# Reworked start-up of the hybrid conv decode kernel: PE warm-up, interleaved first three projection units, piecewise loading of x and states, piecewise sums of squares

A Trainium2 kernel in Tile, reviewed for correctness before it was run.

## The reference

~~~python
import jax, jax.numpy as jnp
from jax import lax
import numpy as np
D_MODEL = 2048
BATCH = 1
SEQ = 256
DEPTH = 1
DEC_BATCH = 8
DEC_SEQ = 8
PAST_LEN = 2048
PAGE_SIZE = 128
D_A = D_MODEL
D_B = D_MODEL
CONV_A_WIDTH = 3
CONV_B_WIDTH = 31
D_FF = ((8 * D_MODEL // 3 + 255) // 256) * 256
RMS_EPS = 1e-6
LN_EPS = 1e-5
IN_SPLITS = [D_A, 2 * D_A, 3 * D_A, 3 * D_A + D_B, 3 * D_A + 2 * D_B, 3 * D_A + 2 * D_B + D_MODEL]
N_IN = 3 * D_A + 2 * D_B + 2 * D_MODEL
kernel_name = "hybrid_shortconv_conformerconv_decode_step"
def _rmsnorm(x, g):
    xf = x.astype(jnp.float32)
    y = xf * lax.rsqrt(jnp.mean(xf * xf, axis=-1, keepdims=True) + RMS_EPS)
    return (y * g.astype(jnp.float32)).astype(x.dtype)
def _layernorm(x, g, b):
    xf = x.astype(jnp.float32)
    mu = jnp.mean(xf, axis=-1, keepdims=True)
    xc = xf - mu
    var = jnp.mean(xc * xc, axis=-1, keepdims=True)
    y = xc * lax.rsqrt(var + LN_EPS) * g.astype(jnp.float32) + b.astype(jnp.float32)
    return y.astype(x.dtype)
def _causal_depthwise(x, buf, w):
    width, ch = w.shape
    xp = jnp.concatenate([buf.astype(x.dtype), x], axis=1)
    y = lax.conv_general_dilated(
        xp, w.astype(x.dtype)[:, None, :], window_strides=(1,), padding='VALID',
        dimension_numbers=('NWC', 'WIO', 'NWC'), feature_group_count=ch)
    return y, xp[:, xp.shape[1] - (width - 1):]
def _layer(x, buf_a, buf_b, norm_mix_g, w_in, conv_a_w, w_out_a, conv_b_w, conv_b_bias,
           ln_b_g, ln_b_b, w_out_b, w_o, norm_ffn_g, w_gate, w_up, w_down):
    h = _rmsnorm(x, norm_mix_g)
    proj = jnp.einsum('btd,dn->btn', h, w_in)
    b_a, c_a, v_a, glu_a, glu_b, gate_a, gate_b = jnp.split(proj, IN_SPLITS, axis=-1)
    conv_a, new_a = _causal_depthwise(c_a * v_a, buf_a, conv_a_w)
    y_a = jnp.einsum('btc,cd->btd', b_a * conv_a, w_out_a)
    u = glu_a * jax.nn.sigmoid(glu_b)
    conv_b, new_b = _causal_depthwise(u, buf_b, conv_b_w)
    z = jax.nn.silu(_layernorm(conv_b + conv_b_bias, ln_b_g, ln_b_b))
    y_b = jnp.einsum('btc,cd->btd', z, w_out_b)
    merged = jax.nn.sigmoid(gate_a) * y_a + jax.nn.sigmoid(gate_b) * y_b
    x = x + jnp.einsum('btd,de->bte', merged, w_o)
    h2 = _rmsnorm(x, norm_ffn_g)
    ff = jax.nn.silu(jnp.einsum('btd,df->btf', h2, w_gate)) * jnp.einsum('btd,df->btf', h2, w_up)
    x = x + jnp.einsum('btf,fd->btd', ff, w_down)
    return x, new_a, new_b
def setup_inputs(seed: int = 0) -> dict:
    key = jax.random.key(seed)
    ks = jax.random.split(key, 20)
    f32 = jnp.float32
    nrm = lambda k, shape, scale: jax.random.normal(k, shape, f32) * scale
    return {
        "x_prompt": nrm(ks[0], (BATCH, SEQ, D_MODEL), 1.0),
        "x_sample": nrm(ks[1], (DEC_BATCH, DEC_SEQ, D_MODEL), 1.0),
        "state_conv_a": nrm(ks[2], (DEPTH, DEC_BATCH, CONV_A_WIDTH - 1, D_A), 0.5),
        "state_conv_b": nrm(ks[3], (DEPTH, DEC_BATCH, CONV_B_WIDTH - 1, D_B), 0.5),
        "norm_mix_g": 1.0 + nrm(ks[4], (DEPTH, D_MODEL), 0.02),
        "w_in": nrm(ks[5], (DEPTH, D_MODEL, N_IN), D_MODEL ** -0.5),
        "conv_a_w": nrm(ks[6], (DEPTH, CONV_A_WIDTH, D_A), CONV_A_WIDTH ** -0.5),
        "w_out_a": nrm(ks[7], (DEPTH, D_A, D_MODEL), D_A ** -0.5),
        "conv_b_w": nrm(ks[8], (DEPTH, CONV_B_WIDTH, D_B), CONV_B_WIDTH ** -0.5),
        "conv_b_bias": nrm(ks[9], (DEPTH, D_B), 0.02),
        "ln_b_g": 1.0 + nrm(ks[10], (DEPTH, D_B), 0.02),
        "ln_b_b": nrm(ks[11], (DEPTH, D_B), 0.02),
        "w_out_b": nrm(ks[12], (DEPTH, D_B, D_MODEL), D_B ** -0.5),
        "w_o": nrm(ks[13], (DEPTH, D_MODEL, D_MODEL), D_MODEL ** -0.5),
        "norm_ffn_g": 1.0 + nrm(ks[14], (DEPTH, D_MODEL), 0.02),
        "w_gate": nrm(ks[15], (DEPTH, D_MODEL, D_FF), D_MODEL ** -0.5),
        "w_up": nrm(ks[16], (DEPTH, D_MODEL, D_FF), D_MODEL ** -0.5),
        "w_down": nrm(ks[17], (DEPTH, D_FF, D_MODEL), D_FF ** -0.5),
        "final_norm_g": 1.0 + nrm(ks[18], (D_MODEL,), 0.02),
    }
def reference(x_prompt, x_sample, state_conv_a, state_conv_b, norm_mix_g, w_in, conv_a_w, w_out_a,
              conv_b_w, conv_b_bias, ln_b_g, ln_b_b, w_out_b, w_o, norm_ffn_g, w_gate, w_up, w_down,
              final_norm_g):
    xp, xs = x_prompt, x_sample
    pa, pb, sa, sb = [], [], [], []
    for l in range(DEPTH):
        params = (norm_mix_g[l], w_in[l], conv_a_w[l], w_out_a[l], conv_b_w[l], conv_b_bias[l],
                  ln_b_g[l], ln_b_b[l], w_out_b[l], w_o[l], norm_ffn_g[l], w_gate[l], w_up[l], w_down[l])
        zero_a = jnp.zeros((xp.shape[0], CONV_A_WIDTH - 1, D_A), xp.dtype)
        zero_b = jnp.zeros((xp.shape[0], CONV_B_WIDTH - 1, D_B), xp.dtype)
        xp, na, nb = _layer(xp, zero_a, zero_b, *params)
        pa.append(na)
        pb.append(nb)
        xs, ma, mb = _layer(xs, state_conv_a[l], state_conv_b[l], *params)
        sa.append(ma)
        sb.append(mb)
    y_prompt = _rmsnorm(xp, final_norm_g)
    y_sample = _rmsnorm(xs, final_norm_g)
    return (y_prompt, y_sample, jnp.stack(pa), jnp.stack(pb), jnp.stack(sa), jnp.stack(sb))
_drawn_inputs = setup_inputs
def setup_inputs(seed=0):
    import zlib
    import numpy as np
    out = dict(_drawn_inputs(seed))
    spreads = {}
    factors = {'conv_b_bias': 4.284,
     'ln_b_g': 7.909,
     'ln_b_b': 8.0,
     'norm_ffn_g': 4.273,
     'final_norm_g': 2.845}
    for name, (base, spread) in spreads.items():
        noise = np.random.default_rng([zlib.crc32(name.encode()), seed]).standard_normal(out[name].shape)
        drawn = base * np.exp(spread * noise) if base else spread * noise
        out[name] = __import__('jax').numpy.asarray(drawn.astype(out[name].dtype))
    for name, factor in factors.items():
        out[name] = (out[name] * factor).astype(out[name].dtype)
    return out
~~~

## The kernel before

This version passed the check below.

~~~python
from contextlib import ExitStack
import concourse.bass as bass
import concourse.tile as tile
from concourse import mybir
from concourse.masks import make_identity
from concourse._compat import with_exitstack
F32 = mybir.dt.float32
F32R = mybir.dt.float32r
I32 = mybir.dt.int32
AF = mybir.ActivationFunctionType
ALU = mybir.AluOpType
PSUM = bass.MemoryType.PSUM
P = 128
D = 2048
NC = D // P
T = 320
TP = 256
SB, SS = 8, 8
TS = SB * SS
WA, WB = 3, 31
DFF = 5632
NF = DFF // P
RMS_EPS = 1e-6
LN_EPS = 1e-5
KP = 4
NB = 256
RAW_BUFS = 5
SPL_BUFS = 3
SLOTS = 100
DMA_AHEAD = 4
SPL_AHEAD = 2
@with_exitstack
def trunk_kernel(ctx: ExitStack, tc: tile.TileContext, a):
    nc = tc.nc
    ve, ac, te = nc.vector, nc.scalar, nc.tensor
    const = ctx.enter_context(tc.tile_pool(name="const", bufs=1))
    io = ctx.enter_context(tc.tile_pool(name="io", bufs=3))
    wp = ctx.enter_context(tc.tile_pool(name="wp", bufs=SPL_BUFS))
    cp = ctx.enter_context(tc.tile_pool(name="cp", bufs=SLOTS))
    sm = ctx.enter_context(tc.tile_pool(name="sm", bufs=1))
    ps_acc = ctx.enter_context(tc.tile_pool(name="ps_acc", bufs=6, space=PSUM))
    ps_t = ctx.enter_context(tc.tile_pool(name="ps_t", bufs=2, space=PSUM))
    uid = [0]
    def nm(s):
        uid[0] += 1
        return f"{s}_{uid[0]}"
    def slot(s, dt=F32, shape=(P, T)):
        return cp.tile(list(shape), dt, tag="c", name=nm(s))
    def iot(s, rows=P):
        return io.tile([rows, D], F32, tag="io", name=nm(s))
    def pst(s, shape=(P, 512)):
        return ps_t.tile(list(shape), F32, tag="t", name=nm(s))
    xv = [a["x_prompt"][0, 0:P], a["x_prompt"][0, P:TP], a["x_sample"].rearrange("b t d -> (b t) d")]
    blk = [(0, P), (P, P), (2 * P, TS)]
    HD = D // 2
    xt = [iot("xt") for _ in range(3)]
    def load_x(q):
        hs = slice(q * HD // 2, (q + 1) * HD // 2)
        for i in range(3):
            nc.sync.dma_start(out=xt[i][: blk[i][1], hs], in_=xv[i][:, hs])
    grow = const.tile([NC, P], F32, name="grow")
    nc.scalar.dma_start(out=grow, in_=a["norm_mix_g"].rearrange("o (c p) -> (o c) p", p=P))
    load_x(0)
    ident = const.tile([P, P], F32, name="ident")
    make_identity(nc, ident)
    ones = const.tile([P, P], F32, name="ones")
    nc.gpsimd.memset(ones, 1.0)
    warm = const.tile([P, 1], F32, name="warm")
    ac.activation(out=warm, in_=ones[:, 0:1], func=AF.Sigmoid)
    gmix = const.tile([P, NC], F32, name="gmix")
    pp = pst("pp")
    te.transpose(out=pp[:, 0:NC], in_=grow, identity=ident[:NC, :NC])
    ve.tensor_copy(out=gmix, in_=pp[:, 0:NC])
    prow = const.tile([P, 5, P], F32, name="prow")
    prm = const.tile([P, 5 * P], F32, name="prm")
    def load_params():
        r0 = 16
        for n, rows in (("norm_ffn_g", 16), ("conv_b_bias", 16), ("ln_b_g", 16), ("ln_b_b", 16)):
            nc.sync.dma_start(out=prow[r0 : r0 + rows, 0, :], in_=a[n].rearrange("o (c p) -> (o c) p", p=P))
            r0 += rows
        nc.sync.dma_start(out=prow[0:16, 0, :], in_=a["final_norm_g"].rearrange("(c p) -> c p", p=P))
        nc.sync.dma_start(out=prow[80:128, 0, :], in_=a["conv_a_w"].rearrange("o j (c p) -> (o j c) p", p=P))
        cbv = a["conv_b_w"].rearrange("o j (c p) -> (o j c) p", p=P)
        nc.sync.dma_start(out=prow[:, 1:4, :], in_=cbv[0:384].rearrange("(t q) p -> q t p", q=P))
        nc.sync.dma_start(out=prow[0:112, 4, :], in_=cbv[384:496])
        pp = pst("pp")
        for t in range(4):
            te.transpose(out=pp[:, t * P : (t + 1) * P], in_=prow[:, t, :], identity=ident)
        ve.tensor_copy(out=prm[:, 0:512], in_=pp)
        pp = pst("pp")
        te.transpose(out=pp[:, 0:112], in_=prow[0:112, 4, :], identity=ident[:112, :112])
        ve.tensor_copy(out=prm[:, 512:624], in_=pp[:, 0:112])
    def col(i):
        return prm[:, i : i + 1]
    g_mix = lambda c: gmix[:, c : c + 1]
    g_fin = lambda c: col(c)
    g_ffn = lambda c: col(16 + c)
    b_cb = lambda c: col(32 + c)
    g_ln = lambda c: col(48 + c)
    b_ln = lambda c: col(64 + c)
    w_ca = lambda j, c: col(80 + j * 16 + c)
    w_cb = lambda j, c: col(128 + j * 16 + c)
    pieces = []
    units = []
    def unit(w, n0, k0, nk, acts, post, nj=2):
        u = {"post": post, "acts": acts, "nk": nk, "nj": nj, "pieces": []}
        for k in range(0, nk, KP):
            q = {"w": w, "n0": n0, "k0": k0 + k, "ka": k, "n": min(KP, nk - k), "nb": nj * P}
            u["pieces"].append(len(pieces))
            pieces.append(q)
        units.append(u)
    nload = [0]
    last_load = [None]
    nsplit = [0]
    def load_to(i):
        while nload[0] <= min(i, len(pieces) - 1):
            q = pieces[nload[0]]
            n, nb = q["n"], q["nb"]
            r = wp.tile([P, KP, NB], F32, tag="raw", bufs=RAW_BUFS, name=nm("raw"))
            last_load[0] = nc.sync.dma_start(
                out=r[:, :n, :nb],
                in_=q["w"][q["k0"] * P : (q["k0"] + n) * P, q["n0"] : q["n0"] + nb].rearrange("(k p) n -> p k n", p=P),
            )
            q["raw"] = r
            nload[0] += 1
    def split_to(i):
        while nsplit[0] <= min(i, len(pieces) - 1):
            q = pieces[nsplit[0]]
            load_to(nsplit[0])
            n, nb = q["n"], q["nb"]
            h = wp.tile([P, KP, NB], F32R, tag="whi", name=nm("whi"))
            l = wp.tile([P, KP, NB], F32R, tag="wlo", name=nm("wlo"))
            step = 2 if nsplit[0] == 0 else n
            for k in range(0, n, step):
                ks = slice(k, k + step)
                ac.copy(out=h[:, ks, :nb], in_=q["raw"][:, ks, :nb])
                ve.tensor_tensor(out=l[:, ks, :nb], in0=q["raw"][:, ks, :nb], in1=h[:, ks, :nb].bitcast(F32), op=ALU.subtract)
            q["hi"], q["lo"] = h, l
            nsplit[0] += 1
    late = []
    def flush_late():
        for f in late:
            f()
        late.clear()
    bg = []
    credit = [0.0]
    def pump(us):
        credit[0] = min(credit[0], 0.0) + us
        while bg and credit[0] > 0:
            c, f = bg.pop(0)
            f()
            credit[0] -= c
    def drain():
        pump(1e9)
        credit[0] = 0.0
    def run(u, budget, pre=None, ahead=SPL_AHEAD):
        acc = [ps_acc.tile([P, 512], F32, tag="acc", name=nm("acc")) for _ in range(u["nj"])]
        hi, lo = u["acts"]()
        nk = u["nk"]
        def prod(q, k, j):
            kk = q["ka"] + k
            wh = q["hi"][:, k, j * P : (j + 1) * P]
            wl = q["lo"][:, k, j * P : (j + 1) * P]
            o = acc[j][:, :T]
            te.matmul(o, wh, hi[kk], start=(kk == 0), stop=False)
            te.matmul(o, wh, lo[kk], start=False, stop=False)
            te.matmul(o, wl, hi[kk], start=False, stop=(kk == nk - 1))
        for n, pi in enumerate(u["pieces"]):
            load_to(pi + DMA_AHEAD)
            if pre:
                pre(n)
            split_to(pi + ahead)
            q = pieces[pi]
            for k in range(q["n"]):
                for j in range(u["nj"]):
                    prod(q, k, j)
            if n == 0:
                flush_late()
            pump(budget)
        u["post"](acc)
    def hilo(val, s):
        h = slot(s + "h", F32R)
        l = slot(s + "l", F32R)
        ac.copy(out=h, in_=val)
        ve.tensor_tensor(out=l, in0=val, in1=h.bitcast(F32), op=ALU.subtract)
        return h, l
    def rsqrt(v, y, t, shape):
        s = tuple(slice(0, x) for x in shape)
        vv, yy, tt = v[s], y[s], t[s]
        ve.tensor_scalar(out=tt.bitcast(I32), in0=vv.bitcast(I32), scalar1=1, scalar2=None, op0=ALU.logical_shift_right)
        ve.tensor_scalar(
            out=yy.bitcast(I32), in0=tt.bitcast(I32), scalar1=-1.0, scalar2=float(0x5F3759DF), op0=ALU.mult, op1=ALU.add
        )
        for _ in range(3):
            ve.tensor_tensor(out=tt, in0=yy, in1=vv, op=ALU.mult)
            ve.scalar_tensor_tensor(out=tt, in0=tt, scalar=-0.5, in1=yy, op0=ALU.mult, op1=ALU.mult)
            ve.scalar_tensor_tensor(out=yy, in0=tt, scalar=1.5, in1=yy, op0=ALU.add, op1=ALU.mult)
    def csum(dst, src, c):
        if c == 0:
            ve.tensor_copy(out=dst, in_=src)
        else:
            ve.tensor_tensor(out=dst, in0=dst, in1=src, op=ALU.add)
    xs = tc.dram_tile([NC, P, T], F32, name="x_scratch")
    ss = sm.tile([P, 3], F32, name="ss")
    ss2 = sm.tile([P, 3], F32, name="ss2")
    rst = sm.tile([P, 3], F32, name="rst")
    rtmp = sm.tile([P, 3], F32, name="rtmp")
    rb = sm.tile([P, T], F32, name="rb")
    ve.memset(ss, 1.0)
    ve.memset(ss2, 1.0)
    xc = [None] * NC
    x_last = {}
    r_hi, r_lo = [None] * NC, [None] * NC
    h_hi, h_lo = [None] * NC, [None] * NC
    def x_chunk(c):
        px = ps_acc.tile([P, 512], F32, tag="acc", name=nm("px"))
        for i, (t0, n) in enumerate(blk):
            te.transpose(out=px[:, t0 : t0 + n], in_=xt[i][:n, c * P : (c + 1) * P], identity=ident[:n, :n])
        r_hi[c] = slot("rh", F32R)
        r_lo[c] = slot("rl", F32R)
        ac.activation(out=r_hi[c], in_=px[:, :T], func=AF.Copy, scale=g_mix(c))
        ve.scalar_tensor_tensor(
            out=r_lo[c], in0=px[:, :T], scalar=g_mix(c), in1=r_hi[c].bitcast(F32), op0=ALU.mult, op1=ALU.subtract
        )
        xc[c] = slot("xc")
        if c % 2:
            x_last["ve"] = ve.tensor_copy(out=xc[c], in_=px[:, :T]).ins
        else:
            x_last["ac"] = ac.copy(out=xc[c], in_=px[:, :T]).ins
    def x_stat():
        with tc.issue_after(x_last["ve"]), tc.issue_after(x_last["ac"]):
            x_squares()
    def x_squares():
        for i, (_, n) in enumerate(blk):
            j1 = wp.tile([P, HD], F32, tag="raw", bufs=RAW_BUFS, name=nm("junk"))
            j2 = wp.tile([P, HD], F32, tag="raw", bufs=RAW_BUFS, name=nm("junk"))
            ac.activation(out=j1[:n, :], in_=xt[i][:n, 0:HD], func=AF.Square, accum_out=ss[:n, i : i + 1])
            ve.scalar_tensor_tensor(
                out=j2[:n, :], in0=xt[i][:n, HD:D], scalar=1.0, in1=xt[i][:n, HD:D],
                op0=ALU.mult, op1=ALU.mult, accum_out=ss2[:n, i : i + 1],
            )
    def x_factor():
        ve.tensor_tensor(out=ss, in0=ss, in1=ss2, op=ALU.add)
        ve.tensor_scalar(out=ss, in0=ss, scalar1=1.0 / D, scalar2=RMS_EPS, op0=ALU.mult, op1=ALU.add)
        rsqrt(ss, rst, rtmp, (P, 3))
        rps = pst("rps")
        for i, (t0, n) in enumerate(blk):
            dg = slot("dg", shape=(P, P))
            ve.tensor_scalar(out=dg[:n, :n], in0=ident[:n, :n], scalar1=rst[:n, i : i + 1], scalar2=None, op0=ALU.mult)
            te.matmul(rps[:, t0 : t0 + n], ones[:n, :], dg[:n, :n], start=(i == 0), stop=(i == 2), skip_group_check=True)
        ve.tensor_copy(out=rb, in_=rps[:, :T])
    def x_norm(c):
        nc.sync.dma_start(out=xs[c], in_=xc[c])
        hr = slot("hr")
        ve.scalar_tensor_tensor(out=hr, in0=xc[c], scalar=g_mix(c), in1=rb, op0=ALU.mult, op1=ALU.mult)
        h_hi[c], h_lo[c] = hilo(hr, "h")
    acts_r = lambda: (r_hi, r_lo)
    acts_h = lambda: (h_hi, h_lo)
    lnacc = sm.tile([P, T], F32, name="lnacc")
    stb = []
    def load_states():
        sbv = a["state_conv_b"].rearrange("o b j d -> (o b j) d")
        for i in range(2):
            t = iot("stb", 120)
            nc.sync.dma_start(out=t, in_=sbv[i * 120 : (i + 1) * 120])
            stb.append(t)
    def states_through():
        with tc.issue_after(last_load[0].ins):
            nc.sync.dma_start(out=a["new_b_s"][0, :, 0 : WB - 1 - SS, :], in_=a["state_conv_b"][0, :, SS : WB - 1, :])
    w_in = a["w_in"][0]
    O_B, O_C, O_V, O_GA, O_GB, O_SA, O_SB = (i * D for i in range(7))
    cb = [None] * NC
    sg = {}
    ex = [None] * NC
    def conv_b_tasks(c, up, st):
        tasks = []
        win = []
        def first():
            w = iot("win")[:, : (T // SS) * 40].rearrange("p (g k) -> p g k", k=40)
            win.append(w)
            nc.gpsimd.memset(w[:, 0:4, 0:32], 0.0)
            ub = up.rearrange("p (g t) -> p g t", t=SS)
            for i in range(5):
                g0 = 4 - i
                g1 = T // SS if i == 4 else TP // SS
                ac.copy(out=w[:, g0:g1, 8 * i : 8 * i + 8], in_=ub[:, 0 : g1 - g0, :])
            ac.copy(out=w[:, TP // SS :, 2:32], in_=st)
            cb[c] = slot("cb")
            ac.activation(out=cb[c], in_=up, func=AF.Identity, scale=w_cb(WB - 1, c), bias=b_cb(c))
        def tap(j):
            o = cb[c].rearrange("p (g t) -> p g t", t=SS)
            ve.scalar_tensor_tensor(out=o, in0=win[0][:, :, j + 2 : j + 10], scalar=w_cb(j, c), in1=o, op0=ALU.mult, op1=ALU.add)
        tasks.append((0.1, first))
        for j in range(WB - 2, -1, -1):
            tasks.append((0.42, lambda j=j: tap(j)))
        tasks.append((0.4, lambda: csum(lnacc, cb[c], c)))
        return tasks
    def post_gb(b, raw):
        def f(acc):
            if b == 0:
                x_stat()
                x_factor()
                load_states()
                load_state_a()
                load_params()
            for j in range(2):
                s = slot("sg")
                if raw:
                    ve.tensor_tensor(out=s, in0=acc[j][:, :T], in1=rb, op=ALU.mult)
                    ac.activation(out=s, in_=s, func=AF.Sigmoid)
                else:
                    ac.activation(out=s, in_=acc[j][:, :T], func=AF.Sigmoid)
                sg[2 * b + j] = s
                c = 2 * b + j
                pt = pst("sT")
                for i in range(2):
                    te.transpose(out=pt[:, i * 120 : (i + 1) * 120], in_=stb[i][:, c * P : (c + 1) * P], identity=ident[:120, :120])
                ex[c] = slot("ext", shape=(P, SB, WB - 1))
                ac.copy(out=ex[c], in_=pt[:, 0:240].rearrange("p (b j) -> p b j", b=SB))
        return f
    def post_ga(b, raw):
        def f(acc):
            uo = slot("uo", shape=(WB - 1 + TS, NB))
            for j in range(2):
                c = 2 * b + j
                up = slot("up")
                ve.tensor_tensor(out=up, in0=acc[j][:, :T], in1=sg.pop(c), op=ALU.mult)
                if raw:
                    ve.tensor_tensor(out=up, in0=up, in1=rb, op=ALU.mult)
                pt = pst("uT")
                te.transpose(out=pt[: WB - 1 + TS, 0:P], in_=up[:, TP - (WB - 1) : T], identity=ident)
                ac.copy(out=uo[:, j * P : (j + 1) * P], in_=pt[: WB - 1 + TS, 0:P])
                bg.extend(conv_b_tasks(c, up, ex[c]))
            cs = slice(b * NB, (b + 1) * NB)
            nc.sync.dma_start(out=a["new_b_p"][0, 0, :, cs], in_=uo[: WB - 1])
            nc.sync.dma_start(out=a["new_b_s"][0, :, WB - 1 - SS : WB - 1, cs], in_=uo[WB - 1 :])
        return f
    csb = {}
    cva = {}
    sta = {}
    sar = []
    cvg = [None]
    a_hi, a_lo = [None] * NC, [None] * NC
    SR = SB * (WA - 1)
    VG = 7
    def load_state_a():
        for h in range(2):
            rows = slot("sar", shape=(P, P))
            for c in range(NC // 2):
                nc.sync.dma_start(
                    out=rows[c * SR : (c + 1) * SR, :],
                    in_=a["state_conv_a"].rearrange("o b j d -> (o b j) d")[:, (h * NC // 2 + c) * P : (h * NC // 2 + c + 1) * P],
                )
            sar.append(rows)
    def turn_state_a():
        t = slot("sta", shape=(P, NC * SR))
        pt = pst("aT")
        for h in range(2):
            te.transpose(out=pt[:, h * P : (h + 1) * P], in_=sar[h], identity=ident)
        ac.copy(out=t, in_=pt[:, 0 : NC * SR])
        sta[0] = t
    def rows_a(c0, n):
        w = 2 * (SB + 1)
        pt = pst("vT")
        te.transpose(out=pt[: w * n, 0:P], in_=cvg[0], identity=ident)
        vo = slot("vo", shape=(w * VG, P))
        ac.copy(out=vo[: w * n, :], in_=pt[: w * n, 0:P])
        cs = slice(c0 * P, (c0 + n) * P)
        nc.sync.dma_start(out=a["new_a_p"][0, 0, :, cs].rearrange("j (c p) -> j c p", p=P), in_=vo[: 2 * n])
        nc.sync.dma_start(
            out=a["new_a_s"][0, :, :, cs].rearrange("b j (c p) -> (b j) c p", p=P), in_=vo[2 * n : w * n]
        )
    def post_c(b):
        def f(acc):
            if b == 0:
                turn_state_a()
            for j in range(2):
                s = slot("cs")
                ac.copy(out=s, in_=acc[j][:, :T])
                csb[2 * b + j] = s
        return f
    def post_v(b):
        def f(acc):
            for j in range(2):
                c = 2 * b + j
                cvp = slot("cvp")
                cve = slot("cve", shape=(P, SB, WA - 1 + SS))
                ac.copy(out=cve[:, :, 0 : WA - 1], in_=sta[0][:, c * SR : (c + 1) * SR].rearrange("p (b j) -> p b j", b=SB))
                ve.tensor_tensor(out=cvp, in0=acc[j][:, :T], in1=csb.pop(c), op=ALU.mult)
                ac.copy(out=cve[:, :, WA - 1 :], in_=cvp[:, TP:T].rearrange("p (b t) -> p b t", b=SB))
                g, cg = c - c % VG, c % VG
                ng = min(VG, NC - g)
                if cg == 0:
                    cvg[0] = slot("cvl", shape=(P, 2 * (SB + 1) * ng))
                ac.copy(
                    out=cvg[0].rearrange("p (i t c) -> p i t c", t=2, c=ng)[:, :, :, cg],
                    in_=cvp[:, TP - SS : T].rearrange("p (i t) -> p i t", t=SS)[:, :, SS - 2 :],
                )
                if cg == ng - 1:
                    rows_a(g, ng)
                o = slot("ca")
                os_ = o[:, TP:T].rearrange("p (b t) -> p b t", b=SB)
                ac.activation(out=o, in_=cvp, func=AF.Copy, scale=w_ca(2, c))
                for t in (1, 0):
                    s_ = WA - 1 - t
                    oo = o[:, s_:TP]
                    ve.scalar_tensor_tensor(out=oo, in0=cvp[:, 0 : TP - s_], scalar=w_ca(t, c), in1=oo, op0=ALU.mult, op1=ALU.add)
                    ve.scalar_tensor_tensor(out=os_, in0=cve[:, :, t : t + SS], scalar=w_ca(t, c), in1=os_, op0=ALU.mult, op1=ALU.add)
                cva[c] = o
        return f
    def post_b(b):
        def f(acc):
            for j in range(2):
                c = 2 * b + j
                v = slot("av")
                ve.tensor_tensor(out=v, in0=acc[j][:, :T], in1=cva.pop(c), op=ALU.mult)
                a_hi[c], a_lo[c] = hilo(v, "a")
        return f
    mu = rb
    lnv = sm.tile([P, T], F32, name="lnv")
    lnr = sm.tile([P, T], F32, name="lnr")
    lnt = sm.tile([P, T], F32, name="lnt")
    z_hi, z_lo = [None] * NC, [None] * NC
    def ln_tasks():
        tasks = []
        def mean():
            p = pst("mu")
            te.matmul(p[:, :T], ones, lnacc, start=True, stop=True)
            ve.tensor_scalar(out=mu, in0=p[:, :T], scalar1=1.0 / D, scalar2=None, op0=ALU.mult)
        tasks.append((0.5, mean))
        def center(c):
            ve.tensor_tensor(out=cb[c], in0=cb[c], in1=mu, op=ALU.subtract)
            q = slot("sq")
            ac.activation(out=q, in_=cb[c], func=AF.Square)
            csum(lnacc, q, c)
        for c in range(NC):
            tasks.append((0.8, lambda c=c: center(c)))
        def var():
            p = pst("var")
            te.matmul(p[:, :T], ones, lnacc, start=True, stop=True)
            ve.tensor_scalar(out=lnv, in0=p[:, :T], scalar1=1.0 / D, scalar2=LN_EPS, op0=ALU.mult, op1=ALU.add)
            rsqrt(lnv, lnr, lnt, (P, T))
        tasks.append((5.0, var))
        def norm(c):
            z = cb[c]
            ve.tensor_tensor(out=z, in0=z, in1=lnr, op=ALU.mult)
            s = slot("sz")
            ac.activation(out=s, in_=z, func=AF.Sigmoid, scale=g_ln(c), bias=b_ln(c))
            ve.tensor_scalar(out=z, in0=z, scalar1=g_ln(c), scalar2=b_ln(c), op0=ALU.mult, op1=ALU.add)
            ve.tensor_tensor(out=z, in0=z, in1=s, op=ALU.mult)
        for c in range(NC):
            tasks.append((1.1, lambda c=c: norm(c)))
        return tasks
    def zsplit(c):
        z_hi[c], z_lo[c] = hilo(cb[c], "z")
    gts = {}
    m_a = [None] * NC
    m_hi, m_lo = [None] * NC, [None] * NC
    def post_gate(b):
        def f(acc):
            for j in range(2):
                s = slot("gt")
                ac.activation(out=s, in_=acc[j][:, :T], func=AF.Sigmoid)
                gts[2 * b + j] = s
        return f
    def post_ya(b):
        def f(acc):
            for j in range(2):
                c = 2 * b + j
                m_a[c] = slot("ma")
                ve.tensor_tensor(out=m_a[c], in0=acc[j][:, :T], in1=gts.pop(c), op=ALU.mult)
        return f
    def post_yb(b):
        def f(acc):
            for j in range(2):
                c = 2 * b + j
                t = slot("mt")
                ve.tensor_tensor(out=t, in0=acc[j][:, :T], in1=gts.pop(c), op=ALU.mult)
                ve.tensor_tensor(out=t, in0=t, in1=m_a[c], op=ALU.add)
                m_hi[c], m_lo[c] = hilo(t, "m")
        return f
    x2 = [None] * NC
    g_hi, g_lo = [None] * NC, [None] * NC
    facc, rf = lnacc, lnr
    def post_o(b):
        def f(acc):
            for j in range(2):
                c = 2 * b + j
                xr = slot("xr")
                nc.sync.dma_start(out=xr, in_=xs[c])
                x2[c] = slot("x2")
                ve.tensor_tensor(out=x2[c], in0=acc[j][:, :T], in1=xr, op=ALU.add)
                h = slot("gh", F32R)
                l = slot("gl", F32R)
                ac.activation(out=h, in_=x2[c], func=AF.Copy, scale=g_ffn(c))
                ve.scalar_tensor_tensor(out=l, in0=x2[c], scalar=g_ffn(c), in1=h.bitcast(F32), op0=ALU.mult, op1=ALU.subtract)
                g_hi[c], g_lo[c] = h, l
                q = slot("sq")
                ac.activation(out=q, in_=x2[c], func=AF.Square)
                csum(facc, q, c)
        return f
    def ffn_stat():
        p = pst("fv")
        te.matmul(p[:, :T], ones, facc, start=True, stop=True)
        ve.tensor_scalar(out=lnv, in0=p[:, :T], scalar1=1.0 / D, scalar2=RMS_EPS, op0=ALU.mult, op1=ALU.add)
        rsqrt(lnv, rf, lnt, (P, T))
    f_hi, f_lo = [None] * NF, [None] * NF
    fp = {}
    def post_g(f0):
        def f(acc):
            for j in range(2):
                t = slot("ft")
                s = slot("fs")
                ve.tensor_tensor(out=t, in0=acc[j][:, :T], in1=rf, op=ALU.mult)
                ac.activation(out=s, in_=t, func=AF.Sigmoid)
                ve.tensor_tensor(out=t, in0=t, in1=s, op=ALU.mult)
                ve.tensor_tensor(out=t, in0=t, in1=rf, op=ALU.mult)
                fp[f0 + j] = t
        return f
    def post_u(f0):
        def f(acc):
            for j in range(2):
                t = fp.pop(f0 + j)
                ve.tensor_tensor(out=t, in0=acc[j][:, :T], in1=t, op=ALU.mult)
                f_hi[f0 + j], f_lo[f0 + j] = hilo(t, "f")
        return f
    def post_d1(b):
        def f(acc):
            for j in range(2):
                c = 2 * b + j
                ve.tensor_tensor(out=x2[c], in0=acc[j][:, :T], in1=x2[c], op=ALU.add)
        return f
    yt = []
    pv = []
    pv_last = [None]
    outs = [a["y_prompt"][0, 0:P], a["y_prompt"][0, P:TP], a["y_sample"].rearrange("b t d -> (b t) d")]
    def tok_sum(src, first, last):
        for i, (t0, n) in enumerate(blk):
            pv_last[0] = te.matmul(pv[0][:n, i : i + 1], src[:, t0 : t0 + n], ones[:, 0:1], start=(first and i == 0), stop=last, skip_group_check=True).ins
    def last_chunk(acc, c):
        x3 = x2[c]
        ve.tensor_tensor(out=x3, in0=acc[:, :T], in1=x3, op=ALU.add)
        xg = slot("xg")
        q = slot("sq")
        ac.activation(out=q, in_=x3, func=AF.Square)
        ve.tensor_scalar(out=xg, in0=x3, scalar1=g_fin(c), scalar2=None, op0=ALU.mult)
        return xg, q
    def post_d2(c0, n):
        def f(acc):
            if not yt:
                yt.extend(iot("yt") for _ in range(3))
            for j in range(n):
                c = c0 + j
                xg, q = last_chunk(acc[j], c)
                fin = c == NC - 1
                if fin:
                    pv.append(pst("pv"))
                    tok_sum(facc, True, False)
                    tok_sum(q, False, True)
                else:
                    csum(facc, q, c)
                if c == 0:
                    ac.activation(out=warm, in_=facc[:, 0:1], func=AF.Sqrt)
                if fin:
                    with tc.issue_after(pv_last[0]):
                        pa = to_rows(xg)
                    finish(pa)
                else:
                    late.append(lambda c=c, xg=xg: rows_out(c, xg))
        return f
    def to_rows(xg):
        pa = pst("ya")
        for i, (t0, n) in enumerate(blk):
            te.transpose(out=pa[:n, i * P : (i + 1) * P], in_=xg[:, t0 : t0 + n], identity=ident)
        return pa
    def rows_out(c, xg):
        pa = to_rows(xg)
        cs = slice(c * P, (c + 1) * P)
        ac.copy(out=yt[0][:, cs], in_=pa[:, 0:P])
        ac.copy(out=yt[1][:, cs], in_=pa[:, P : 2 * P])
        ac.copy(out=yt[2][:TS, cs], in_=pa[:TS, 2 * P : 3 * P])
    def finish(pa):
        p = pv[0]
        ve.tensor_scalar(out=ss[:, 0:2], in0=p[:, 0:2], scalar1=1.0 / D, scalar2=RMS_EPS, op0=ALU.mult, op1=ALU.add)
        ve.tensor_scalar(out=ss[:TS, 2:3], in0=p[:TS, 2:3], scalar1=1.0 / D, scalar2=RMS_EPS, op0=ALU.mult, op1=ALU.add)
        ac.activation(out=rtmp, in_=ss, func=AF.Sqrt)
        ve.reciprocal(out=rst, in_=rtmp)
        ve.tensor_tensor(out=rtmp, in0=rst, in1=rst, op=ALU.mult)
        ve.tensor_tensor(out=rtmp, in0=rtmp, in1=ss, op=ALU.mult)
        ve.tensor_scalar(out=rtmp, in0=rtmp, scalar1=-0.5, scalar2=1.5, op0=ALU.mult, op1=ALU.add)
        ve.tensor_tensor(out=rst, in0=rst, in1=rtmp, op=ALU.mult)
        for i, (_, n) in enumerate(blk):
            r = rst[:n, i : i + 1]
            for h in range(2):
                lo_, hi_ = h * HD, h * HD + HD - h * P
                md = lo_ + 640
                ve.tensor_scalar(out=yt[i][:n, lo_:md], in0=yt[i][:n, lo_:md], scalar1=r, scalar2=None, op0=ALU.mult)
                ac.activation(out=yt[i][:n, md:hi_], in_=yt[i][:n, md:hi_], func=AF.Copy, scale=r)
                if h:
                    ve.tensor_scalar(out=yt[i][:n, hi_:D], in0=pa[:n, i * P : (i + 1) * P], scalar1=r, scalar2=None, op0=ALU.mult)
                nc.sync.dma_start(out=outs[i][:, h * HD : (h + 1) * HD], in_=yt[i][:n, h * HD : (h + 1) * HD])
    wg, wu, wd = a["w_gate"][0], a["w_up"][0], a["w_down"][0]
    seq = []
    def add(w, n0, k0, nk, acts, post, budget, nj=2, **kw):
        unit(w, n0, k0, nk, acts, post, nj)
        seq.append((len(units) - 1, budget, kw))
    def mark(f):
        seq.append((f, 0, None))
    def pre_x(n):
        for c in range(4 * n, 4 * n + 4):
            x_chunk(c)
    def pre_h(base):
        def f(n):
            x_norm(base + n)
        return f
    BG1, BG2, BG3 = 1.3, 1.3, 1.1
    for b in range(NC // 2):
        raw = b < 3
        acts = acts_r if raw else acts_h
        kg, ka = ({"pre": pre_h(8 * b - 8)}, {"pre": pre_h(8 * b - 4)}) if 0 < b < 3 else ({}, {})
        if b == 0:
            kg = {"pre": pre_x, "ahead": 1}
        add(w_in, O_GB + b * NB, 0, NC, acts, post_gb(b, raw), BG1, **kg)
        add(w_in, O_GA + b * NB, 0, NC, acts, post_ga(b, raw), BG1, **ka)
    mark(states_through)
    for b in range(NC // 2):
        add(w_in, O_C + b * NB, 0, NC, acts_h, post_c(b), BG2)
        add(w_in, O_V + b * NB, 0, NC, acts_h, post_v(b), BG2)
        add(w_in, O_B + b * NB, 0, NC, acts_h, post_b(b), BG2)
    mark(lambda: bg.extend(ln_tasks()))
    for b in range(NC // 2):
        add(w_in, O_SA + b * NB, 0, NC, acts_h, post_gate(b), BG3)
        add(a["w_out_a"][0], b * NB, 0, NC, lambda: (a_hi, a_lo), post_ya(b), BG3)
    mark(lambda: bg.extend((0.8, lambda c=c: zsplit(c)) for c in range(NC)))
    for b in range(NC // 2):
        add(w_in, O_SB + b * NB, 0, NC, acts_h, post_gate(b), BG3)
    mark(drain)
    for b in range(NC // 2):
        add(a["w_out_b"][0], b * NB, 0, NC, lambda: (z_hi, z_lo), post_yb(b), 0)
    for b in range(NC // 2):
        add(a["w_o"][0], b * NB, 0, NC, lambda: (m_hi, m_lo), post_o(b), 0)
    mark(ffn_stat)
    HF = NF // 2
    for half in range(2):
        for b in range(HF // 2):
            f0 = half * HF + 2 * b
            add(wg, f0 * P, 0, NC, lambda: (g_hi, g_lo), post_g(f0), 0)
            add(wu, f0 * P, 0, NC, lambda: (g_hi, g_lo), post_u(f0), 0)
        acts = lambda half=half: (f_hi[half * HF : (half + 1) * HF], f_lo[half * HF : (half + 1) * HF])
        if half == 0:
            for b in range(NC // 2):
                add(wd, b * NB, 0, HF, acts, post_d1(b), 0)
        else:
            for b in range(NC // 2 - 1):
                add(wd, b * NB, HF, HF, acts, post_d2(2 * b, 2), 0)
            for c in (NC - 2, NC - 1):
                add(wd, c * P, HF, HF, acts, post_d2(c, 1), 0, nj=1)
    load_to(0)
    load_x(1)
    load_to(1)
    load_x(2)
    load_x(3)
    load_to(2)
    split_to(0)
    for what, budget, kw in seq:
        if callable(what):
            what()
        else:
            run(units[what], budget, **kw)
_INS = [
    "x_prompt", "x_sample", "state_conv_a", "state_conv_b", "norm_mix_g", "w_in", "conv_a_w", "w_out_a",
    "conv_b_w", "conv_b_bias", "ln_b_g", "ln_b_b", "w_out_b", "w_o", "norm_ffn_g", "w_gate", "w_up", "w_down",
    "final_norm_g",
]
_OUTS = [
    ("y_prompt", (1, TP, D)),
    ("y_sample", (SB, SS, D)),
    ("new_a_p", (1, 1, WA - 1, D)),
    ("new_b_p", (1, 1, WB - 1, D)),
    ("new_a_s", (1, SB, WA - 1, D)),
    ("new_b_s", (1, SB, WB - 1, D)),
]
def kernel(**inputs):
    import numpy as _np
    import concourse.bacc as _bacc
    import concourse.tile as _tile
    from concourse import mybir as _mybir
    from concourse.bass_utils import run_bass_kernel_spmd as _run
    nc = _bacc.Bacc("TRN2", target_bir_lowering=False, num_devices=1)
    arrays, args = {}, {}
    for name in _INS:
        x = _np.ascontiguousarray(inputs[name])
        arrays[f"in_{name}"] = x
        args[name] = nc.dram_tensor(f"in_{name}", x.shape, _mybir.dt.from_np(x.dtype), kind="ExternalInput").ap()
    for name, shape in _OUTS:
        args[name] = nc.dram_tensor(f"out_{name}", shape, F32, kind="ExternalOutput").ap()
    with _tile.TileContext(nc, schedule_with_timeline_sim=True) as tc:
        trunk_kernel(tc, args)
    r = _run(nc, [arrays], core_ids=[0])
    return tuple(r.results[0][f"out_{name}"] for name, _ in _OUTS)
~~~

## The change

The change shortens the start of the kernel. Ten matmuls over a zeroed tile warm the PE while the first inputs arrive. The first three projection units run as one interleaved group, so each quarter of x feeds three units as soon as it lands. Loads of x, parameters and conv states are spread between the weight loads. The squares for the first RMS norm are summed quarter by quarter, in place in the x tiles, and combined just before the first post step needs the row factor.

~~~diff
--- before.py
+++ after.py
@@ -53,24 +53,32 @@
     xv = [a["x_prompt"][0, 0:P], a["x_prompt"][0, P:TP], a["x_sample"].rearrange("b t d -> (b t) d")]
     blk = [(0, P), (P, P), (2 * P, TS)]
     HD = D // 2
     xt = [iot("xt") for _ in range(3)]
-    def load_x(q):
-        hs = slice(q * HD // 2, (q + 1) * HD // 2)
-        for i in range(3):
-            nc.sync.dma_start(out=xt[i][: blk[i][1], hs], in_=xv[i][:, hs])
+    def load_x(c0, c1, queues):
+        hs = slice(c0 * P, c1 * P)
+        for i, q in enumerate(queues):
+            q.dma_start(out=xt[i][: blk[i][1], hs], in_=xv[i][:, hs])
+    sp, aq = nc.sync, nc.scalar
+    nc.gpsimd.memset(xt[2][TS:P, :], 0.0)
+    load_x(0, 2, (sp, aq, aq))
     grow = const.tile([NC, P], F32, name="grow")
-    nc.scalar.dma_start(out=grow, in_=a["norm_mix_g"].rearrange("o (c p) -> (o c) p", p=P))
-    load_x(0)
+    aq.dma_start(out=grow, in_=a["norm_mix_g"].rearrange("o (c p) -> (o c) p", p=P))
+    idle = slot("idle", F32R)
+    ve.memset(idle.bitcast(F32), 0.0)
+    o = pst("spin")
+    for _ in range(10):
+        first = te.matmul(o[:, :T], idle[:, 0:P], idle, start=True, stop=True, skip_group_check=True).ins
     ident = const.tile([P, P], F32, name="ident")
     make_identity(nc, ident)
     ones = const.tile([P, P], F32, name="ones")
     nc.gpsimd.memset(ones, 1.0)
     warm = const.tile([P, 1], F32, name="warm")
     ac.activation(out=warm, in_=ones[:, 0:1], func=AF.Sigmoid)
     gmix = const.tile([P, NC], F32, name="gmix")
-    pp = pst("pp")
-    te.transpose(out=pp[:, 0:NC], in_=grow, identity=ident[:NC, :NC])
+    with tc.issue_after(first):
+        pp = pst("pp")
+        te.transpose(out=pp[:, 0:NC], in_=grow, identity=ident[:NC, :NC])
     ve.tensor_copy(out=gmix, in_=pp[:, 0:NC])
     prow = const.tile([P, 5, P], F32, name="prow")
     prm = const.tile([P, 5 * P], F32, name="prm")
     def load_params():
@@ -82,8 +90,9 @@
         nc.sync.dma_start(out=prow[80:128, 0, :], in_=a["conv_a_w"].rearrange("o j (c p) -> (o j c) p", p=P))
         cbv = a["conv_b_w"].rearrange("o j (c p) -> (o j c) p", p=P)
         nc.sync.dma_start(out=prow[:, 1:4, :], in_=cbv[0:384].rearrange("(t q) p -> q t p", q=P))
         nc.sync.dma_start(out=prow[0:112, 4, :], in_=cbv[384:496])
+    def turn_params():
         pp = pst("pp")
         for t in range(4):
             te.transpose(out=pp[:, t * P : (t + 1) * P], in_=prow[:, t, :], identity=ident)
         ve.tensor_copy(out=prm[:, 0:512], in_=pp)
@@ -108,20 +117,36 @@
             q = {"w": w, "n0": n0, "k0": k0 + k, "ka": k, "n": min(KP, nk - k), "nb": nj * P}
             u["pieces"].append(len(pieces))
             pieces.append(q)
         units.append(u)
+    def group(specs):
+        us = []
+        for w, n0, acts, post in specs:
+            us.append({"post": post, "acts": acts, "nk": NC, "nj": 2, "pieces": []})
+            units.append(us[-1])
+        for k in range(0, NC, KP):
+            for u, (w, n0, _, _) in zip(us, specs):
+                u["pieces"].append(len(pieces))
+                pieces.append({"w": w, "n0": n0, "k0": k, "ka": k, "n": KP, "nb": NB})
+        return us
     nload = [0]
+    after_load = {}
     last_load = [None]
     nsplit = [0]
     def load_to(i):
         while nload[0] <= min(i, len(pieces) - 1):
             q = pieces[nload[0]]
             n, nb = q["n"], q["nb"]
             r = wp.tile([P, KP, NB], F32, tag="raw", bufs=RAW_BUFS, name=nm("raw"))
-            last_load[0] = nc.sync.dma_start(
-                out=r[:, :n, :nb],
-                in_=q["w"][q["k0"] * P : (q["k0"] + n) * P, q["n0"] : q["n0"] + nb].rearrange("(k p) n -> p k n", p=P),
-            )
+            step = 2 if nload[0] == 0 else n
+            for k in range(0, n, step):
+                r0 = (q["k0"] + k) * P
+                last_load[0] = nc.sync.dma_start(
+                    out=r[:, k : k + step, :nb],
+                    in_=q["w"][r0 : r0 + step * P, q["n0"] : q["n0"] + nb].rearrange("(k p) n -> p k n", p=P),
+                )
+                if (nload[0], k) in after_load:
+                    after_load[nload[0], k]()
             q["raw"] = r
             nload[0] += 1
     def split_to(i):
         while nsplit[0] <= min(i, len(pieces) - 1):
@@ -129,15 +154,18 @@
             load_to(nsplit[0])
             n, nb = q["n"], q["nb"]
             h = wp.tile([P, KP, NB], F32R, tag="whi", name=nm("whi"))
             l = wp.tile([P, KP, NB], F32R, tag="wlo", name=nm("wlo"))
-            step = 2 if nsplit[0] == 0 else n
-            for k in range(0, n, step):
-                ks = slice(k, k + step)
-                ac.copy(out=h[:, ks, :nb], in_=q["raw"][:, ks, :nb])
-                ve.tensor_tensor(out=l[:, ks, :nb], in0=q["raw"][:, ks, :nb], in1=h[:, ks, :nb].bitcast(F32), op=ALU.subtract)
             q["hi"], q["lo"] = h, l
+            if nsplit[0]:
+                split(q, 0, n)
             nsplit[0] += 1
+    def split(q, k0, k1):
+        ks, nb = slice(k0, k1), q["nb"]
+        ac.copy(out=q["hi"][:, ks, :nb], in_=q["raw"][:, ks, :nb])
+        ve.tensor_tensor(
+            out=q["lo"][:, ks, :nb], in0=q["raw"][:, ks, :nb], in1=q["hi"][:, ks, :nb].bitcast(F32), op=ALU.subtract
+        )
     late = []
     def flush_late():
         for f in late:
             f()
@@ -152,9 +180,9 @@
             credit[0] -= c
     def drain():
         pump(1e9)
         credit[0] = 0.0
-    def run(u, budget, pre=None, ahead=SPL_AHEAD):
+    def begin(u):
         acc = [ps_acc.tile([P, 512], F32, tag="acc", name=nm("acc")) for _ in range(u["nj"])]
         hi, lo = u["acts"]()
         nk = u["nk"]
         def prod(q, k, j):
@@ -164,8 +192,26 @@
             o = acc[j][:, :T]
             te.matmul(o, wh, hi[kk], start=(kk == 0), stop=False)
             te.matmul(o, wh, lo[kk], start=False, stop=False)
             te.matmul(o, wl, hi[kk], start=False, stop=(kk == nk - 1))
+        return acc, prod
+    def run_group(us, at):
+        on = [begin(u) for u in us]
+        for r in range(NC // KP):
+            for m, u in enumerate(us):
+                pi = u["pieces"][r]
+                load_to(pi + DMA_AHEAD)
+                acc, prod = on[m]
+                for k in range(KP):
+                    at(r, m, k)
+                    if k == 0:
+                        split_to(pi + 1)
+                    for j in range(2):
+                        prod(pieces[pi], k, j)
+                if r == NC // KP - 1:
+                    u["post"](acc)
+    def run(u, budget, pre=None, ahead=SPL_AHEAD):
+        acc, prod = begin(u)
         for n, pi in enumerate(u["pieces"]):
             load_to(pi + DMA_AHEAD)
             if pre:
                 pre(n)
@@ -201,22 +247,21 @@
         else:
             ve.tensor_tensor(out=dst, in0=dst, in1=src, op=ALU.add)
     xs = tc.dram_tile([NC, P, T], F32, name="x_scratch")
     ss = sm.tile([P, 3], F32, name="ss")
-    ss2 = sm.tile([P, 3], F32, name="ss2")
+    sq4 = sm.tile([P, 3, 4], F32, name="sq4")
     rst = sm.tile([P, 3], F32, name="rst")
     rtmp = sm.tile([P, 3], F32, name="rtmp")
     rb = sm.tile([P, T], F32, name="rb")
-    ve.memset(ss, 1.0)
-    ve.memset(ss2, 1.0)
     xc = [None] * NC
     x_last = {}
     r_hi, r_lo = [None] * NC, [None] * NC
     h_hi, h_lo = [None] * NC, [None] * NC
     def x_chunk(c):
-        px = ps_acc.tile([P, 512], F32, tag="acc", name=nm("px"))
-        for i, (t0, n) in enumerate(blk):
-            te.transpose(out=px[:, t0 : t0 + n], in_=xt[i][:n, c * P : (c + 1) * P], identity=ident[:n, :n])
+        px = pst("px")
+        with tc.issue_after(first):
+            for i, (t0, _) in enumerate(blk):
+                te.transpose(out=px[:, t0 : t0 + P], in_=xt[i][:, c * P : (c + 1) * P], identity=ident)
         r_hi[c] = slot("rh", F32R)
         r_lo[c] = slot("rl", F32R)
         ac.activation(out=r_hi[c], in_=px[:, :T], func=AF.Copy, scale=g_mix(c))
         ve.scalar_tensor_tensor(
@@ -226,22 +271,20 @@
         if c % 2:
             x_last["ve"] = ve.tensor_copy(out=xc[c], in_=px[:, :T]).ins
         else:
             x_last["ac"] = ac.copy(out=xc[c], in_=px[:, :T]).ins
-    def x_stat():
+    def x_squares(q):
         with tc.issue_after(x_last["ve"]), tc.issue_after(x_last["ac"]):
-            x_squares()
-    def x_squares():
-        for i, (_, n) in enumerate(blk):
-            j1 = wp.tile([P, HD], F32, tag="raw", bufs=RAW_BUFS, name=nm("junk"))
-            j2 = wp.tile([P, HD], F32, tag="raw", bufs=RAW_BUFS, name=nm("junk"))
-            ac.activation(out=j1[:n, :], in_=xt[i][:n, 0:HD], func=AF.Square, accum_out=ss[:n, i : i + 1])
-            ve.scalar_tensor_tensor(
-                out=j2[:n, :], in0=xt[i][:n, HD:D], scalar=1.0, in1=xt[i][:n, HD:D],
-                op0=ALU.mult, op1=ALU.mult, accum_out=ss2[:n, i : i + 1],
-            )
+            for i in range(3):
+                v = xt[i][:, q * 4 * P : (q + 1) * 4 * P]
+                if i == 1:
+                    ve.scalar_tensor_tensor(
+                        out=v, in0=v, scalar=1.0, in1=v, op0=ALU.mult, op1=ALU.mult, accum_out=sq4[:, i, q : q + 1]
+                    )
+                else:
+                    ac.activation(out=v, in_=v, func=AF.Square, accum_out=sq4[:, i, q : q + 1])
     def x_factor():
-        ve.tensor_tensor(out=ss, in0=ss, in1=ss2, op=ALU.add)
+        ve.tensor_reduce(out=ss, in_=sq4, axis=mybir.AxisListType.X, op=ALU.add)
         ve.tensor_scalar(out=ss, in0=ss, scalar1=1.0 / D, scalar2=RMS_EPS, op0=ALU.mult, op1=ALU.add)
         rsqrt(ss, rst, rtmp, (P, 3))
         rps = pst("rps")
         for i, (t0, n) in enumerate(blk):
@@ -257,14 +300,15 @@
     acts_r = lambda: (r_hi, r_lo)
     acts_h = lambda: (h_hi, h_lo)
     lnacc = sm.tile([P, T], F32, name="lnacc")
     stb = []
-    def load_states():
+    def load_states(b):
         sbv = a["state_conv_b"].rearrange("o b j d -> (o b j) d")
+        cs = slice(b * NB, (b + 1) * NB)
+        if not stb:
+            stb.extend(iot("stb", 120) for _ in range(2))
         for i in range(2):
-            t = iot("stb", 120)
-            nc.sync.dma_start(out=t, in_=sbv[i * 120 : (i + 1) * 120])
-            stb.append(t)
+            nc.sync.dma_start(out=stb[i][:, cs], in_=sbv[i * 120 : (i + 1) * 120, cs])
     def states_through():
         with tc.issue_after(last_load[0].ins):
             nc.sync.dma_start(out=a["new_b_s"][0, :, 0 : WB - 1 - SS, :], in_=a["state_conv_b"][0, :, SS : WB - 1, :])
     w_in = a["w_in"][0]
@@ -297,33 +341,36 @@
         return tasks
     def post_gb(b, raw):
         def f(acc):
             if b == 0:
-                x_stat()
-                x_factor()
-                load_states()
+                load_states(0)
+                load_states(1)
+                turn_params()
+            elif b < NC // 2 - 1:
+                load_states(b + 1)
+            if b == 3:
                 load_state_a()
-                load_params()
             for j in range(2):
                 s = slot("sg")
                 if raw:
                     ve.tensor_tensor(out=s, in0=acc[j][:, :T], in1=rb, op=ALU.mult)
                     ac.activation(out=s, in_=s, func=AF.Sigmoid)
                 else:
                     ac.activation(out=s, in_=acc[j][:, :T], func=AF.Sigmoid)
                 sg[2 * b + j] = s
+        return f
+    def turn_state_b(c):
+        pt = pst("sT")
+        for i in range(2):
+            te.transpose(out=pt[:, i * 120 : (i + 1) * 120], in_=stb[i][:, c * P : (c + 1) * P], identity=ident[:120, :120])
+        ex[c] = slot("ext", shape=(P, SB, WB - 1))
+        ac.copy(out=ex[c], in_=pt[:, 0:240].rearrange("p (b j) -> p b j", b=SB))
+    def post_ga(b, raw):
+        def f(acc):
+            uo = slot("uo", shape=(WB - 1 + TS, NB))
+            for j in range(2):
                 c = 2 * b + j
-                pt = pst("sT")
-                for i in range(2):
-                    te.transpose(out=pt[:, i * 120 : (i + 1) * 120], in_=stb[i][:, c * P : (c + 1) * P], identity=ident[:120, :120])
-                ex[c] = slot("ext", shape=(P, SB, WB - 1))
-                ac.copy(out=ex[c], in_=pt[:, 0:240].rearrange("p (b j) -> p b j", b=SB))
-        return f
-    def post_ga(b, raw):
-        def f(acc):
-            uo = slot("uo", shape=(WB - 1 + TS, NB))
-            for j in range(2):
-                c = 2 * b + j
+                turn_state_b(c)
                 up = slot("up")
                 ve.tensor_tensor(out=up, in0=acc[j][:, :T], in1=sg.pop(c), op=ALU.mult)
                 if raw:
                     ve.tensor_tensor(out=up, in0=up, in1=rb, op=ALU.mult)
@@ -605,24 +652,44 @@
         unit(w, n0, k0, nk, acts, post, nj)
         seq.append((len(units) - 1, budget, kw))
     def mark(f):
         seq.append((f, 0, None))
-    def pre_x(n):
-        for c in range(4 * n, 4 * n + 4):
-            x_chunk(c)
-    def pre_h(base):
+    def at_start(r, m, k):
+        if r == 0 and m == 0:
+            if k == 0:
+                x_chunk(0)
+                split_to(0)
+                split(pieces[0], 0, 2)
+                x_chunk(1)
+            elif k == 1:
+                x_chunk(2)
+                split(pieces[0], 2, 4)
+            elif k == 2:
+                x_chunk(3)
+        elif m and r < 3 and k % 2 == 0:
+            x_chunk(4 * r + 4 + 2 * (m - 1) + k // 2)
+        elif m == 0 and k == 1:
+            x_squares(r - 1)
+        if r == 3 and m == 0 and k == 0:
+            x_squares(3)
+            x_factor()
+    def pre_h(base, of):
         def f(n):
-            x_norm(base + n)
+            for c in range((base + n) * NC // of, (base + n + 1) * NC // of):
+                x_norm(c)
         return f
     BG1, BG2, BG3 = 1.3, 1.3, 1.1
-    for b in range(NC // 2):
-        raw = b < 3
-        acts = acts_r if raw else acts_h
-        kg, ka = ({"pre": pre_h(8 * b - 8)}, {"pre": pre_h(8 * b - 4)}) if 0 < b < 3 else ({}, {})
-        if b == 0:
-            kg = {"pre": pre_x, "ahead": 1}
-        add(w_in, O_GB + b * NB, 0, NC, acts, post_gb(b, raw), BG1, **kg)
-        add(w_in, O_GA + b * NB, 0, NC, acts, post_ga(b, raw), BG1, **ka)
+    first_units = group([
+        (w_in, O_GB, acts_r, post_gb(0, True)),
+        (w_in, O_GA, acts_r, post_ga(0, True)),
+        (w_in, O_GB + NB, acts_r, post_gb(1, True)),
+    ])
+    add(w_in, O_GA + NB, 0, NC, acts_r, post_ga(1, True), 0.9, pre=pre_h(0, 12))
+    add(w_in, O_GB + 2 * NB, 0, NC, acts_r, post_gb(2, True), 0.9, pre=pre_h(4, 12))
+    add(w_in, O_GA + 2 * NB, 0, NC, acts_r, post_ga(2, True), 0.9, pre=pre_h(8, 12))
+    for b in range(3, NC // 2):
+        add(w_in, O_GB + b * NB, 0, NC, acts_h, post_gb(b, False), BG1)
+        add(w_in, O_GA + b * NB, 0, NC, acts_h, post_ga(b, False), BG1)
     mark(states_through)
     for b in range(NC // 2):
         add(w_in, O_C + b * NB, 0, NC, acts_h, post_c(b), BG2)
         add(w_in, O_V + b * NB, 0, NC, acts_h, post_v(b), BG2)
@@ -654,15 +721,15 @@
             for b in range(NC // 2 - 1):
                 add(wd, b * NB, HF, HF, acts, post_d2(2 * b, 2), 0)
             for c in (NC - 2, NC - 1):
                 add(wd, c * P, HF, HF, acts, post_d2(c, 1), 0, nj=1)
-    load_to(0)
-    load_x(1)
-    load_to(1)
-    load_x(2)
-    load_x(3)
-    load_to(2)
-    split_to(0)
+    sps = (sp, sp, sp)
+    after_load[0, 0] = lambda: load_x(2, 4, sps)
+    after_load[2, 0] = lambda: load_x(4, 8, sps)
+    after_load[3, 0] = load_params
+    after_load[5, 0] = lambda: load_x(8, 12, sps)
+    after_load[8, 0] = lambda: load_x(12, 16, sps)
+    run_group(first_units, at_start)
     for what, budget, kw in seq:
         if callable(what):
             what()
         else:
~~~

## The check

The check is the build for the chip, then a run in the instruction-level simulator with its race detector on. The run must end, and the outputs must be finite and agree with the reference within bounds. The ways it can end:

A. it passes
B. a data race: two accesses to the same memory (SBUF, PSUM or DRAM) that nothing orders, a PSUM bank conflict among them
C. a semaphore race: a wait that different increments can meet, or an increment or clear that is not ordered with a wait and can change what the wait sees
D. deadlock or hang: instructions wait on each other for ever, whether the build finds the cycle, the simulator stops, or the run times out
E. NaN or inf turns up in an output or on the way
F. wrong values: finite, but they differ from the reference by more than the check allows
G. a read of memory that was never written or still holds another tile's data, or an access out of bounds
H. the build refuses the kernel: no space, an operand or instruction that the hardware rules do not allow, or a check of the builder such as low-precision accumulation
I. the chip stops the program with an error

## The review, before the run

**RMS statistic (`sq4`, `ss`, `rst`, `rb`): the place that deserves the least trust.** `sq4` is `[P, 3, 4]`, and quarter `q` is written only by `x_squares(q)`. `x_factor` reads all of it: `ve.tensor_reduce(out=ss, in_=sq4, ...)`. The old `ve.memset(ss, 1.0)` and `ve.memset(ss2, 1.0)` are gone, and nothing initialises `sq4`.

The calls made by `at_start` that touch `sq4` are, in trace order:
- r=1, m=0, k=1: `x_squares(0)`
- r=2, m=0, k=1: `x_squares(1)`
- r=3, m=0, k=0: `x_squares(3)`, then `x_factor()`
- r=3, m=0, k=1: `x_squares(2)`, from `elif m == 0 and k == 1: x_squares(r - 1)`

The reduction is therefore traced one k step before quarter 2 is written. Dependencies follow trace order, so the later write becomes a write-after-read that waits for the reduction. Scheduling cannot repair this.

At the reduction, `sq4[:, :, 2]` is in a `sm` slot with `bufs=1` that no other tile has used. The simulator holds NaN there. All 128×3 sums in `ss` become NaN.

In `rsqrt` the integer seed may be finite, but `tt = yy * vv` is NaN, so `rst` is NaN. Then `dg`, the `rps` matmul and `rb` are NaN. `rb` scales `post_gb(0)`, `post_ga(0)` and every `x_norm`, so the damage reaches y and the states. It is an ordered read, so it is no race.

**xt in place.** `x_squares(q)` overwrites columns of chunks 4q to 4q+3. Those chunks are transposed at least one round earlier: 0–7 in r=0, 8–11 in r=1, 12–15 in r=2. Safe.

**xt[2] padding.** `nc.gpsimd.memset(xt[2][TS:P, :], 0.0)` covers the rows now read by full 128-row transposes and squares. The columns 320–383 of `px` are not read. Safe.

**x loads against chunks.** Pieces 0–4 load at pi=0, which emits columns for chunks 2–7. Piece 5 at pi=1 emits 8–11, used from pi=4. Piece 8 at pi=4 emits 12–15, used from pi=7. Safe.

**PSUM.** The group takes 3×2 = 6 `acc` banks. `px` moved to tag "t" with 2 banks, so the total is still 8. Each accumulation group has its own bank, so interleaving cannot clear another group's bits. `spin` restarts on every matmul and is never read.

**Weights.** `raw` has 5 slots and `load_to(pi + 4)` needs slot pi−1, which was split earlier. `whi` and `wlo` hold at most 3. Piece 0's two half splits each precede the products that use them.

**io slots.** The last use of `xt` is traced before `load_states(0)` first writes `stb`. Two `stb` tiles leave one slot for `win`, as before.

**Tag "c".** At the end of GA2 there are 32 r and 32 h tiles plus about 15 for the conv backlog. At the end of the C/V/B units the count stays below 100. At the end of the SB units there are at most 32 z + 32 h + 16 ma + 16 gt = 96. No slot cycle found.

**States and parameters.** `load_states(b+1)` is emitted in `post_gb(b)`, ahead of its first use in `post_ga(b+1)`, and `turn_params` precedes every use of `prm`. Safe.

**SBUF.** Replacing `ss2` with `sq4` adds 36 bytes per partition before padding, out of roughly 2 KB spare.

**Builder.** `ve.memset(idle.bitcast(F32), 0.0)` feeds F32R matmuls from an F32 write, which no earlier code here does. Zero needs no rounding, but a builder check on the producer's dtype would refuse it. Small risk.

The failure looks certain; its label is less so. The cause is a read of never-written SBUF, and with NaN fill the visible symptom is a non-finite value at or right after the reduction.

Chances: A 2%, B 1%, C 1%, D 2%, E 52%, F 2%, G 34%, H 5%, I 1%.

Forecast: E

## The result

The version read memory that it had not written, or went out of bounds.

~~~text
RuntimeError: Attempt to read data for sbuf tensor sq4_117 (id: 18) accessed memory that's partially uninitialized
~~~

## The repair

A later version passed the same check. Against the failing version:

~~~diff
--- before.py
+++ after.py
@@ -669,7 +669,7 @@
             x_chunk(4 * r + 4 + 2 * (m - 1) + k // 2)
         elif m == 0 and k == 1:
             x_squares(r - 1)
-        if r == 3 and m == 0 and k == 0:
+        elif m == 0 and r == 3 and k == 2:
             x_squares(3)
             x_factor()
     def pre_h(base, of):
~~~

## Why

**The fault.** The statistic for the first RMS norm is now collected in `sq4`, a `[P, 3, 4]` tile with one column per block and quarter of x. `x_squares(q)` writes `accum_out=sq4[:, i, q : q + 1]` for three values of `i`. `x_factor` reads the whole tile at once: `ve.tensor_reduce(out=ss, in_=sq4, axis=mybir.AxisListType.X, op=ALU.add)`. So all four quarters must be summed before `x_factor` is issued.

`at_start(r, m, k)` decides when these calls happen. `run_group` calls it with `r` outermost, then `m`, then `k`. For `m == 0` the calls that touch `sq4` come in this order:

- r=1, k=1: `x_squares(0)`, from `elif m == 0 and k == 1: x_squares(r - 1)`
- r=2, k=1: `x_squares(1)`, from the same branch
- r=3, k=0: `x_squares(3)` and then `x_factor()`, from `if r == 3 and m == 0 and k == 0:`
- r=3, k=1: `x_squares(2)`, from the `elif` again

The closing test fires at k=0, and the lagged branch supplies quarter 2 only at k=1 of the same round. When the reduction is traced, quarters 0, 1 and 3 have writers: 9 of the 12 columns in each partition. The three columns `sq4[:, :, 2]` have none.

Dependencies follow the order in which the code issues the work. The later write of quarter 2 is therefore a write after the read, and no schedule can move it ahead. Nothing initialises `sq4`. The message fits this: it names `sq4_117` and calls the memory "partially uninitialized".

In the version before, `x_stat()` and `x_factor()` stood next to each other in `post_gb`, so the full sums always preceded the read.

**The repair.** It changes one condition, to `elif m == 0 and r == 3 and k == 2:`. In round 3 the order becomes `x_squares(2)` at k=1, then `x_squares(3)` and `x_factor()` at k=2. All 12 columns have a writer before the reduction.

The move is still early enough for the consumer. `u["post"](acc)` for m=0 is called after the k loop of round 3 ends, so `rb` is written before `post_gb(0, True)` reads it.

This cures the fault and does not merely silence the check, because the reduction now adds the real sum of quarter 2. A memset of `sq4` would have quieted the read, and the norm would then have lacked a quarter of its squares (not run).

The change from `if` to `elif` has no part in the cure. At r=3, m=0, k=2 none of the earlier branches holds, so a plain `if` with k == 2 would make the same calls (not run). The rest of the rework is identical in the passing version: the warm-up matmuls, the padding of `xt[2]`, the split loads, the in-place squares and the use of PSUM. None of it caused this failure.

**What stays open.** The message does not name the reading instruction. The reduction is the only line that reads `sq4` as an operand, and the repair moves only `x_factor()`, which holds it, and the `x_squares(3)` before it. The values that would have followed, had the run gone on, are not shown.

## On a chip

Yes, by the code: the reduction would add whatever bytes lie in `sq4[:, :, 2]` in place of the squares of quarter 2, so, unless those bytes happened to hold the right sums, `rst` and `rb` would be wrong, and with them nearly everything computed from the normalised x. What those bytes would hold on a chip is not shown, so the result could be finite and wrong or non-finite, with no error promised.

## The review in hindsight

The review found the cause exactly but chose E where the result was G. The deciding step was listing the `at_start` calls for m=0 in order and noticing that "The reduction is therefore traced one k step before quarter 2 is written." It also saw why scheduling could not help, and that no initialisation of `sq4` remained.

The label went wrong at "with NaN fill the visible symptom is a non-finite value at or right after the reduction". That assumed the unwritten columns would first be noticed as a value. The run reported the read itself. The first half of that same sentence, "The cause is a read of never-written SBUF", already names an event that comes before any NaN in `ss`. Asking which came first, the read or the value, pointed to G.

The areas it closed as safe agree with the repaired version, which changes only where `x_squares(3)` and `x_factor()` are issued and passes.

## What to carry to other kernels

When one reduction over a tile replaces separate sums, list every column's writer and show that each is issued before the read. Where a callback keyed on loop indices issues those writers with a lag, write out the calls of the last round in order, because the closing step can land ahead of the last lagged one. Do not cover such a gap with a memset: it makes the read legal and leaves the sum short. In this simulator, expect an unwritten SBUF read by a Vector instruction, such as this reduction, to be reported at the read, before any bad value appears; do not count on such a report on a chip.
